# A change to a kernel

A Trainium2 kernel in raw Bass. Each change is traced through the code before it is run; then its result is given, and at the end why.

## The inputs

From the reference program:

~~~python
D_MODEL = 2048
BATCH = 1
SEQ = 256
DEPTH = 1
DEC_BATCH = 8
DEC_SEQ = 4
PAST_LEN = 2048
PAGE_SIZE = 128
N_MEM = 256
D_MIX = D_MODEL
D_A = D_MIX // 4
D_B = D_MIX // 4
D_C = D_MIX // 2
CONV_A_WIDTH = 31
S5_GROUP = 16
S5_GROUPS = D_B // S5_GROUP
S5_STATE = 64
SSD_HEAD_DIM = 64
SSD_HEADS = D_C // SSD_HEAD_DIM
SSD_GROUPS = 2
SSD_HPG = SSD_HEADS // SSD_GROUPS
SSD_STATE = 128
SSD_CONV_WIDTH = 4
SSD_CHUNK = 128
D_XBC = D_C + 2 * SSD_GROUPS * SSD_STATE
D_IN = 2 * D_A + D_B + D_C + D_XBC + SSD_HEADS
IN_SPLITS = (D_A, 2 * D_A, 2 * D_A + D_B, 2 * D_A + D_B + D_C, 2 * D_A + D_B + D_C + D_XBC)
XA_HEADS = 4
XA_HEAD_DIM = D_MODEL // XA_HEADS
D_FF = 5504
FFN_CONV_WIDTH = 3
EPS = 1e-6
kernel_name = "hymba_style_conv_s5_ssd_hybrid_step"
~~~

The reference program's inputs, by name, type and shape:

~~~text
x_prompt: float32 [1, 256, 2048]
x_sample: float32 [8, 4, 2048]
mem_prompt: float32 [1, 256, 2048]
cache_mem_k: float32 [1, 8, 256, 4, 512]
cache_mem_v: float32 [1, 8, 256, 4, 512]
state_conv_a: float32 [1, 8, 30, 512]
state_s5_re: float32 [1, 8, 32, 64]
state_s5_im: float32 [1, 8, 32, 64]
state_conv_c: float32 [1, 8, 3, 1536]
state_ssd: float32 [1, 8, 16, 64, 128]
state_ffn_conv: float32 [1, 8, 2, 5504]
norm_mix_w: float32 [1, 2048]
w_in: float32 [1, 2048, 4112]
conv_a_w: float32 [1, 31, 512]
conv_a_b: float32 [1, 512]
ln_a_w: float32 [1, 512]
ln_a_b: float32 [1, 512]
s5_lam_re: float32 [1, 32, 64]
s5_lam_im: float32 [1, 32, 64]
s5_log_dt: float32 [1, 32]
s5_b_re: float32 [1, 32, 64, 16]
s5_b_im: float32 [1, 32, 64, 16]
s5_c_re: float32 [1, 32, 16, 64]
s5_c_im: float32 [1, 32, 16, 64]
s5_d: float32 [1, 512]
s5_glu_w: float32 [1, 512, 512]
s5_glu_b: float32 [1, 512]
conv_c_w: float32 [1, 4, 1536]
conv_c_b: float32 [1, 1536]
ssd_dt_bias: float32 [1, 16]
ssd_a_log: float32 [1, 16]
ssd_d: float32 [1, 16]
ssd_norm_w: float32 [1, 1024]
w_out: float32 [1, 2048, 2048]
norm_xa_w: float32 [1, 2048]
norm_mem_w: float32 [1, 2048]
xa_wq: float32 [1, 2048, 2048]
xa_wk: float32 [1, 2048, 2048]
xa_wv: float32 [1, 2048, 2048]
xa_wo: float32 [1, 2048, 2048]
norm_ffn_w: float32 [1, 2048]
ffn_w_gate: float32 [1, 2048, 5504]
ffn_w_up: float32 [1, 2048, 5504]
ffn_conv_w: float32 [1, 3, 5504]
ffn_conv_b: float32 [1, 5504]
ffn_w_down: float32 [1, 5504, 2048]
final_norm_w: float32 [2048]
~~~

## The kernel

This version passes the check below. Parts that the changes do not touch are left out, as marked.

~~~python
import math
from contextlib import ExitStack
import concourse.bass as bass
from concourse import mybir
F32 = mybir.dt.float32
F32R = mybir.dt.float32r
ALU = mybir.AluOpType
ACT = mybir.ActivationFunctionType
AX = mybir.AxisListType
P = 128
D = 2048
KT = D // P
NP, NB, NL = 256, 8, 4
NS = NB * NL
T = NP + NS
GW = 512
# ... lines 17 to 23 left out
WC, HC = 4, 3
# ... lines 25 to 28 left out
NH, HP, NST = 16, 64, 128
YT = NH * HP // P
XH, XD = 4, 512
NM = 256
MT = NM // P
FF = 5504
FT = FF // P
# ... lines 36 to 41 left out
GORDER = [2, 0, 1, 5, 6, 7, 3, 4]
GROUP_DT = 8 * GW
SERIES = {
    "act_setup": (("s5_exp", 2), ("s5_sin", 2), ("dt_act", 5), ("s5_bus", 4), ("tap_a", 8), ("s5_gelu", 4),
# ... lines 46 to 59 stand in the diff
}
PLACE = {}
for series, kinds in SERIES.items():
    before = 0
    for kind, count in kinds:
        PLACE[kind] = (series, before)
        before += count
# ... lines 67 to 77 left out
def hymba_step(nc, I, O):
    ctx = ExitStack()
    sems = {}
    def S(name):
        name = PLACE.get(name, (name, 0))[0]
        if name not in sems:
            sems[name] = ctx.enter_context(nc.semaphore(name))
        return sems[name]
    def at(name, count):
        return S(name), count + PLACE.get(name, (name, 0))[1]
    def alloc(stack, name, shape, dt=F32):
        return stack.enter_context(nc.sbuf_tensor(name, shape, dt))
    with ctx:
        def sb(name, shape, dt=F32):
            return alloc(ctx, name, shape, dt)
        ident = sb("ident", [P, P])
# ... lines 94 to 96 left out
        bmask = sb("bmask", [P, NB])
# ... lines 98 to 107 left out
        raw = sb("raw", [P, 4, 1024])
# ... lines 109 to 118 left out
        lev = ExitStack()
# ... lines 120 to 124 left out
        lev.close()
        hhi = sb("hhi", [P, KT, T], F32R)
        hlo = sb("hlo", [P, KT, T], F32R)
        lev = ExitStack()
        xtok = alloc(lev, "xtok", [P, 3, D])
        lev.close()
        lev = ExitStack()
        tabC = alloc(lev, "tabC", [P, SJ, NP])
        tabS = alloc(lev, "tabS", [P, SJ, NP])
        lev.close()
        lev = ExitStack()
# ... lines 136 to 150 stand in the diff
            return room[0:18, :, :].rearrange("p a b -> p (a b)")[:, (r % 8) * 512:(r % 8 + 1) * 512]
        mixers = ExitStack()
        lev = ExitStack()
        hT = alloc(lev, "hT", [P, KT, T])
        lev.close()
        lev = ExitStack()
        memT = alloc(lev, "memT", [P, KT, NM])
        lev.close()
        alloc(mixers, "hT_room", [P, KT, T])
# ... lines 160 to 169 left out
        lev = ExitStack()
# ... lines 171 to 179 left out
        lev = ExitStack()
# ... lines 181 to 197 left out
        lev = ExitStack()
# ... lines 199 to 208 left out
        yo = alloc(lev, "yo", [P, P + NS])
        s0 = alloc(lev, "s0", [P, 2, NB, NST])
        s0T = alloc(lev, "s0T", [P, NB, P])
# ... lines 212 to 228 stand in the diff
        act = alloc(lev, "act", [P, FT, T])
        frow = alloc(lev, "frow", [86, 2, P])
        fprm = alloc(lev, "fprm", [P, 4, FT])
        fhrow = alloc(lev, "fhrow", [16, FF])
        lev.close()
        lev = ExitStack()
# ... lines 235 to 240 left out
        spad = alloc(lev, "spad", [P, 4, NB, NL + 2])
        gs = alloc(lev, "gs", [P, 4, T])
        ahi = alloc(lev, "ahi", [P, 2, T], F32R)
        alo = alloc(lev, "alo", [P, 2, T], F32R)
        lev.close()
        lev = ExitStack()
# ... lines 247 to 256 stand in the diff
        def vsplit(ap, n):
            return ap.rearrange("p (a b) -> p a b", a=n)
        def up_sample(t):
            return v3(up[:, t, UP:UP + NB * US], US)
        def xb(t):
            return xbr_a[:, t, :] if t < 7 else xbr_b[:, t - 7, :]
        def xbr_sample(t):
            return v3(xb(t)[:, XP:XP + NB * XS], XS)
# ... lines 265 to 267 left out
        G_OUT, G_Q, G_O, G_FF = 0, 4, 8, 12
        FPAIRS = FF // GW
        FTAIL = (FF - FPAIRS * GW) // P
        NG_B = G_FF + 2 * FPAIRS + 2
        NB_DOWN = NG_B * 8
        DG = 8
        SQ_AT = FT - DG
        S5_AT = 15
# ... lines 276 to 281 stand in the diff
        w_in = I["w_in"][0]
        rows_of = lambda w: w.rearrange("(s k p) n -> s p k n", k=2, p=P)
        def slab_src(w, s, c0, width):
            return rows_of(w)[s][:, :, bass.ds(c0, width)] if not isinstance(c0, int) \
                else rows_of(w)[s][:, :, c0:c0 + width]
        def slab_dst(slot, width):
            return raw[:, slot, 0:2 * width].rearrange("p (k n) -> p k n", k=2)
        def wait_raw(eng, fill, slot):
            eng.wait_ge(*at(f"raw_loaded{slot}", 16 * (fill + 1)))
# ... lines 291 to 318 left out
        def _(sp):
            for t in range(2):
                sp.dma_start(xtok[:, t, :], I["x_prompt"][0, t * P:(t + 1) * P, :]).then_inc(S("x_loaded"), 16)
            sp.dma_start(xtok[0:NS, 2, :], I["x_sample"].rearrange("b l d -> (b l) d")).then_inc(S("x_loaded"), 16)
            def first_states():
# ... lines 324 to 326 left out
                def hist_load(dst, src):
                    sp.dma_start(dst, src).then_inc(S("hist_loaded"), 16)
# ... lines 329 to 340 left out
            for g, cg_ in enumerate(GORDER):
                for s in range(8):
                    sl = 8 * g + s
                    wait_used_A(sp, sl - 4)
# ... lines 345 to 348 left out
                    if sl == 42:
                        sp.wait_ge(*at("s5_prod", 2 * SJ))
# ... lines 351 to 356 left out
            for g in range(8):
                w = I["xa_wk"][0] if g < 4 else I["xa_wv"][0]
                for s in range(8):
                    sl = NA + 8 * g + s
                    wait_used_A(sp, sl - 4)
                    sp.dma_start(slab_dst(sl % 4, GW), slab_src(w, s, (g % 4) * GW, GW))\
                      .then_inc(S(f"raw_loaded{sl % 4}"), 16)
            def split_group(w, g, c0, width=GW, between=None):
                for s in range(8):
                    if between:
                        between(s)
                    if isinstance(g, int) and g == 0 and s < 4:
                        wait_used_A(sp, NS_B + s - 4)
                    else:
                        sp.wait_ge(*at("w_lo", 8 * g + (s - 3)))
                    sp.dma_start(slab_dst(s % 4, width), slab_src(w, s, c0, width))\
                      .then_inc(S(f"raw_loaded{s % 4}"), 16)
            def four_groups(w, g0):
                loop(sp, 4, lambda i: split_group(w, g0 + i, i * GW))
# ... lines 376 to 404 stand in the diff
                split_group(I["ffn_w_up"][0], G_FF + 1 + 2 * i, i * GW)
            loop(sp, FPAIRS, gate_up)
            split_group(I["ffn_w_gate"][0], G_FF + 2 * FPAIRS, FPAIRS * GW, FTAIL * P)
            split_group(I["ffn_w_up"][0], G_FF + 1 + 2 * FPAIRS, FPAIRS * GW, FTAIL * P)
            wd = I["ffn_w_down"][0].rearrange("(f p) n -> f p n", p=P)
            for half in range(2):
                c0 = half * DG * P
                def down(f, j):
                    sp.wait_ge(*at("w_lo", NB_DOWN + half * FT + f - 3))
                    slot = (NB_DOWN + half * FT + j) % 4
                    src = wd[f, :, c0:c0 + DG * P] if isinstance(f, int) \
                        else wd[bass.ds(f, 1), :, c0:c0 + DG * P].rearrange("a p n -> p (a n)")
                    sp.dma_start(raw[:, slot, :], src).then_inc(S(f"raw_loaded{slot}"), 16)
# ... lines 418 to 423 left out
            for n in range(4):
                for t in range(3):
                    w = P if t < 2 else NS
                    if t == 1:
                        sp.wait_ge(*at("y_read_d", n + 1))
                    else:
                        sp.wait_ge(*at("y_read_a", 2 * n + 1 + t // 2))
                    dst = O["y_prompt"][0, t * P:(t + 1) * P, n * 512:(n + 1) * 512] if t < 2 \
                        else O["y_sample"].rearrange("b l d -> (b l) d")[:, n * 512:(n + 1) * 512]
                    sp.dma_start(dst, yst[0:w, 3 * (n % 2) + t, :]).then_inc(S(f"st_y{n % 2}"), 16)
            for name, n in STORES.items():
                sp.wait_ge(*at(name, 16 * n))
        @block.gpsimd
        def _(pool):
# ... lines 438 to 492 left out
            for i in range(2):
                last = hsr[:, i, :, :].rearrange("p j (b l) -> p b j l", l=NL)[:, :, :, NL - 1]
                pool.tensor_copy(s0s[:, i, :].rearrange("p (b j) -> p b j", j=SJ), last).then_inc(S("s5_fin"), 1)
            me.link(pool.memset(sqt[:, :], 0.0))
            for j in range(YT):
# ... lines 498 to 507 left out
                last = eb[:, P:P + NS].rearrange("p (b l) -> p b l", l=NL)[:, :, NL - 1]
# ... lines 509 to 511 left out
            for j in range(YT):
                pool.wait_ge(*at("gated", j + 1))
                dst = ssq if j < 4 else sqt
# ... lines 515 to 521 left out
            for n, ready in enumerate(("x_out", "x_o", "x_down")):
# ... lines 523 to 527 left out
                if n == 2:
# ... lines 529 to 531 left out
                            pool.tensor_tensor(cg[:, m, :], cg[:, m, :], rstd[:, :], ALU.mult)\
                                .then_inc(S("gate_n"), 1)
                    loop(pool, FPAIRS, pair)
# ... lines 535 to 547 stand in the diff
        @block.tensor
        def _(pe):
            def mm(out, l, r, start=True, stop=True):
                return pe.matmul(out, lhsT=l, rhs=r, start=start, stop=stop)
            pe.wait_ge(*at("consts", 1))
            pe.wait_ge(*at("x_loaded", 48))
            for k in range(KT):
# ... lines 555 to 562 left out
                pe.transpose(bk[:, NP:T], xtok[0:NS, 2, k * P:(k + 1) * P], ident[0:NS, 0:NS]).then_inc(S("s0_t"), 1)
# ... lines 564 to 622 left out
            def export(r):
# ... lines 624 to 634 left out
                else:
# ... lines 636 to 641 left out
                    for t in range(4):
# ... lines 643 to 645 left out
                        else:
                            c0 = (4 * (r - 1) + t) * NB * HC
# ... lines 648 to 661 left out
            def hook_in(x):
# ... lines 663 to 690 left out
                if x == 7:
# ... lines 692 to 694 left out
                    for i in range(4):
                        for t in range(4):
                            src = bpad[:, i, 4 * t:4 * t + 4, :].rearrange("p a b -> p (a b)") if i < 2 \
# ... lines 698 to 700 left out
                if x == 10:
                    pe.wait_ge(*at("s0_turned", 25))
                    pe.wait_ge(*at("in_read", 4))
                    for r in range(4):
                        for i in range(2):
                            for jt in range(4):
                                l, row = s5_lhs(i, 4 * jt + r)
                                c0 = (4 * i + jt) * NS
# ... lines 709 to 813 left out
            def k_turn(g):
                for i in range(2):
# ... lines 816 to 818 left out
                    for d in range(2):
                        for t in range(MT):
                            c0 = g * GW + (2 * i + d) * P
# ... lines 822 to 875 left out
            def gate_sums():
                for g in range(2):
# ... lines 878 to 880 left out
                    mm(B[2 + g][:, 0:T], ones[:, :], (ssq if g == 0 else sqt)[:, :]).then_inc(S("gate_mm"), 1)
# ... lines 882 to 910 left out
            def split_group(g, bank0, bank_free, ready, width=GW, between=None):
                for s in range(8):
                    pe.wait_ge(*at("w_lo", 8 * g + (s + 1)))
                    for m in range(width // P):
                        if s == 0:
                            bank_free(m)
                        for kk in range(2):
                            if m == 0:
                                ready(2 * s + kk)
                            k = 2 * s + kk
                            q = split_mm(B[bank0 + m][:, 0:T], s % 2, kk * width + m * P, hhi[:, k, :], hlo[:, k, :],
                                         s == 0 and kk == 0, s == 7 and kk == 1)
                        if s == 7:
                            q.then_inc(S("b_acc"), 1)
                    if s < 7:
                        q.then_inc(S("b_slab"), 1)
                    if between:
                        between(s)
            def never(_):
                pass
            def four_groups(g0, before, read, ready, between=None):
                split_group(g0, 0, before, ready, between=between)
                with pe.Fori(1, 3) as i:
                    split_group(g0 + i, 0, lambda m: pe.wait_ge(*at(read, 4 * i + (m - 3))), never)
                split_group(g0 + 3, 4, never, never)
            def mean_square(n):
                def after(s):
                    if s == 4:
                        pe.wait_ge(*at("ssq_done", n))
                        mm(B[4][:, 0:T], ones[:, :], ssq[:, :]).then_inc(S("sum_mm"), 1)
                return after
            def ready_cat(k):
                name, n = ("cat_a", k + 1) if k < 4 else ("cat_b", k - 3) if k < 8 else ("cat_c", k - 7)
                pe.wait_ge(*at(name, n))
            def before_out(m):
                pe.wait_ge(*at("kv_read", 16))
                pe.wait_ge(*at("gate_read", 2))
# ... lines 948 to 954 stand in the diff
                    pe.wait_ge(*at("p_exp", n - 1))
                for d in range(4):
                    q = mm(B[n % 2][:, 0:NM], qT[:, 4 * h + d, l * P:(l + 1) * P], kT[:, 4 * h + d, :],
                           d == 0, d == 3)
                q.then_inc(S("scores"), 1)
            def p_turn(n):
                pe.wait_ge(*at("p_norm", n + 1))
# ... lines 962 to 1045 stand in the diff
                if s != 4:
                    return
                pe.wait_ge(*at("ff_rows", 16 * 4))
                for i in range(2):
                    q = pe.transpose(B[5][:, i * 86:(i + 1) * 86], frow[:, i, :], ident[0:86, 0:86])
                q.then_inc(S("ff_t"), 1)
                for r in range(2):
                    lo, hi_ = (0, 32) if r == 0 else (32, FT)
                    for t in range(lo, hi_):
                        q = pe.transpose(B[6 + r][:, (t - lo) * 16:(t - lo + 1) * 16], fhrow[:, t * P:(t + 1) * P],
                                         ident[0:16, 0:16])
# ... lines 1057 to 1061 left out
            split_group(G_FF, 0, lambda m: pe.wait_ge(*at("x_o", 9 + m)), lambda k: pe.wait_ge(*at("hffn", k + 1)),
                        between=mean_square(2))
            split_group(G_FF + 1, 4, before_up, never)
            with pe.Fori(1, FPAIRS) as i:
                split_group(G_FF + 2 * i, 0, lambda m: pe.wait_ge(*at("g_read", 4 * i + (m - 3))), never)
                split_group(G_FF + 1 + 2 * i, 4, lambda m: pe.wait_ge(*at("act", 4 * i + (m - 3))), never)
            split_group(G_FF + 2 * FPAIRS, 0, lambda m: pe.wait_ge(*at("g_read", 4 * FPAIRS + m - 3)), never, FTAIL * P)
            split_group(G_FF + 1 + 2 * FPAIRS, 4, lambda m: pe.wait_ge(*at("act", 4 * FPAIRS + m - 3)), never, FTAIL * P)
# ... lines 1070 to 1077 left out
            for half in range(2):
                base = half * FT
                def down(f, j, first, last):
                    pe.wait_ge(*at("w_lo", NB_DOWN + base + f + 1))
                    pe.wait_ge(*at("a_lo", base + f + 1))
                    slot = (NB_DOWN + base + j) % 2
# ... lines 1084 to 1103 left out
            pe.wait_ge(*at("x_down", KT))
# ... lines 1105 to 1126 left out
        def _(sc_):
# ... lines 1128 to 1135 left out
            for t in range(3):
                w = P if t < 2 else NS
                a(hT[:, :, :].rearrange("p a b -> p (a b)")[0:w, 0:D], xtok[0:w, t, :], ACT.Square,
                  accum_out=xsum[0:w, 0, t:t + 1]).then_inc(S("x_sq"), 1)
# ... lines 1140 to 1213 left out
            for t in range(MT):
                a(zs[:, :, :].rearrange("p a b -> p (a b)")[:, 0:D], mtok[:, t, :], ACT.Square,
                  accum_out=msum[:, t:t + 1]).then_inc(S("mem_sq"), 1)
# ... lines 1217 to 1277 left out
            for k in range(KT):
                sc_.wait_ge(*at("mem_t", k // 2 + 1))
                a(memT[:, k, :], B[(6, 7, 2, 3)[(k // 2) % 4]][:, (k % 2) * NM:(k % 2 + 1) * NM], ACT.Copy,
                  scale=col(C_MEM + k)).then_inc(S("memT"), 1)
# ... lines 1282 to 1301 left out
            def split(g, s, width=GW):
                slot = s % 2
# ... lines 1304 to 1323 left out
            def ssd_a(j):
# ... lines 1325 to 1339 left out
                for i in range(2):
# ... lines 1341 to 1343 left out
                    a(s0T[:, 4 * i:4 * i + 4, :], v3(B[6 + i][:, :], P), ACT.Copy).then_inc(S("s0_T"), 1)
# ... lines 1345 to 1347 left out
            for y in range(NKV):
# ... lines 1349 to 1362 left out
                if y == GATE_AT:
                    for g in range(2):
                        sc_.wait_ge(*at("gate_read", g + 1))
# ... lines 1366 to 1370 left out
                if y == NKV - 1:
                    for j in range(YT):
                        sc_.wait_ge(*at("gate_scaled", j + 1))
                        a(hhi[:, 8 + j, :], zs[:, j, :], ACT.Copy).then_inc(S("cat_c_hi"), 1)
# ... lines 1375 to 1386 left out
            def h_hi(w_col, x_name, k):
                sc_.wait_ge(*at(x_name, k + 1))
                a(hhi[:, k, :], xT[:, k, :], ACT.Copy, scale=col(w_col + k)).then_inc(S("h_hi"), 1)
# ... lines 1390 to 1395 left out
            def first_group_after_norm(n, g, w_col, x_name):
                split(g, 0)
                split(g, 1)
                for k in range(12, KT):
# ... lines 1400 to 1403 left out
            for s in range(2, 8):
                split(G_OUT, s)
            groups_1_to_3(G_OUT, h_hi_early(C_XA, "x_out"))
# ... lines 1407 to 1460 stand in the diff
            sc_.dma_start(frow[0:3 * FT - 86, 1, :], cw[86:3 * FT, :]).then_inc(S("ff_rows"), 16)
            sc_.dma_start(frow[3 * FT - 86:86, 1, :], tiles(I["ffn_conv_b"][0])).then_inc(S("ff_rows"), 16)
            sc_.dma_start(fhrow[:, :], I["state_ffn_conv"][0].rearrange("b r c -> (b r) c"))\
# ... lines 1464 to 1471 left out
            def affine(i, m):
# ... lines 1473 to 1476 left out
                a(cg[:, m, :], gs[:, m, :], ACT.Identity, scale=pcol(2, f), bias=pcol(3, f)).then_inc(S("aff"), 1)
                a(spad[:, m, :, 2:2 + NL], vsplit(gs[:, m, NP:T], NB), ACT.Copy).then_inc(S("aff"), 1)
# ... lines 1479 to 1503 left out
            def gate_rows_out():
                for r in range(11):
                    w = P * (min(4 * r + 4, FT) - 4 * r)
                    sc_.wait_ge(*at("fx_t", r + 1))
                    a(fx(r)[:, 0:w], B[r % 8][0:18, 0:w], ACT.Copy).then_inc(S("fx_read"), 1)
                sc_.wait_ge(*at("fx_read", 11))
                for room, f0, nf in ((kT, 0, 4096), (vtok, 4096, FF - 4096)):
                    rows_ = room[:, :, :].rearrange("p a b -> p (a b)")
                    sc_.dma_start(O["p_ffn_conv"][0, 0][:, f0:f0 + nf], rows_[0:2, 0:nf]).then_inc(S("st_ffn"), 16)
                    sc_.dma_start(O["s_ffn_conv"][0].rearrange("b r n -> (b r) n")[:, f0:f0 + nf],
                                  rows_[2:18, 0:nf]).then_inc(S("st_ffn"), 16)
            for half in range(2):
                base = half * FT
                def down(f, j, turn):
                    n = NB_DOWN + base + j
                    slot = n % 2
# ... lines 1520 to 1524 left out
                    a(whi[:, slot, :], raw[:, n % 4, :], ACT.Copy).then_inc(S("w_hi"), 1)
                    a(ahi[:, slot, :], one(act, f), ACT.Copy).then_inc(S("a_hi"), 1)
# ... lines 1527 to 1542 left out
            for n in range(4):
# ... lines 1544 to 1546 left out
                for t in (0, 2):
                    w = P if t < 2 else NS
                    slot = 3 * (n % 2) + t
# ... lines 1550 to 1552 left out
        def _(v):
# ... lines 1554 to 1584 left out
            tt, ts, stt = v.tensor_tensor, v.tensor_scalar, v.scalar_tensor_tensor
# ... lines 1586 to 1876 left out
            src = B[4][:, 0:9 * NH].rearrange("p (q c h) -> p q c h", q=3, c=3)
            dst = tokT[:, :, :].rearrange("p (q c) h -> p q c h", q=3)
# ... lines 1879 to 1996 left out
            for g in range(2):
# ... lines 1998 to 2000 left out
                ts(rstd[:, :] if g == 0 else hbuf[:, 0, :], B[2 + g][:, 0:T], 1.0 / 512, EPS, ALU.mult, ALU.add)\
                    .then_inc(S("gate_read"), 1)
# ... lines 2003 to 2006 left out
            for j in range(YT):
                stt(zs[:, j, :], zs[:, j, :], col(C_SNW + j), rstd[:, :] if j < 4 else hbuf[:, 0, :],
                    ALU.mult, ALU.mult).then_inc(S("gate_scaled"), 1)
            split(G_OUT, 0)
            split(G_OUT, 1)
            for j in range(YT):
                v.wait_ge(*at("cat_c_hi", j + 1))
                q = tt(hlo[:, 8 + j, :], zs[:, j, :], hhi[:, 8 + j, :].bitcast(F32), ALU.subtract)
                q.then_inc(S("cat_c"), 1)
            v.wait_ge(*at("cat_c", 8))
# ... lines 2017 to 2020 left out
            first_group_after_norm(1, G_Q, C_XA, "hxa", add_out)
            groups_1_to_3(G_Q, q_scale, lambda s: None)
            for m in range(GM):
                q_scale(3, m)
            SCALE = 1.0 / math.sqrt(XD)
            def row_max(src, n, name):
                me.link(v.reduce_max(sm[:, n, 0:1], src, axis=AX.X))
                ts(sm[:, n, 1:2], sm[:, n, 0:1], -SCALE, None, ALU.mult).then_inc(S(name), 1)
# ... lines 2029 to 2092 stand in the diff
                split(G_O, s)
            def ffn_columns():
                v.wait_ge(*at("ff_t", 1))
                v.tensor_copy(fprm[:, :, :], v3(B[5][:, 0:4 * FT], FT)).then_inc(S("ff_cols"), 1)
# ... lines 2097 to 2111 left out
            def taps(i, m):
# ... lines 2113 to 2122 left out
                stt(cs, spad[:, m, :, 1:1 + NL], w1, cs, ALU.mult, ALU.add).then_inc(S("tap_step"), 1)
# ... lines 2124 to 2130 left out
                v.tensor_copy(v3(gc[:, 2:18], 2), spad[:, m, :, NL:NL + 2]).then_inc(S("taps"), 1)
# ... lines 2132 to 2168 left out
            for half in range(2):
                base = half * FT
                def down(f, j):
                    slot = (NB_DOWN + base + j) % 2
# ... lines 2173 to 2199 left out
            for n in range(4):
                slot = 3 * (n % 2) + 1
# ... lines 2202 to 2229 left out
~~~

## The check

Each version is built for the chip and then run in the instruction-level simulator with its race detector on. The run must end, and the outputs must be finite and agree with the reference within bounds. A version can fail by a data race, a semaphore race, a deadlock, NaN or inf, wrong values, a read of memory that it has not written, or a refusal by the build. The simulator fills memory that was never written with NaN and refuses most reads of bytes that still belong to an earlier tile. The race detector takes semaphore waits and drains, with what follows from them, as order. Queue order serves between TensorE's matmuls and transposes, except in the row-tile case below; on another engine it does not order a compute instruction's write after an earlier compute instruction's read, whatever the distance. It also counts as data races, when nothing orders them, two engines on one PSUM bank and 32-partition quadrant, reads included; two matmuls from different row tiles of one tiling mode into one bank and quadrant; and two Pool instructions in which different Q7 cores both read or both write the same 16 partitions, the cores being counted from each operand's start partition. A wait on an engine's compute instruction covers its earlier compute instructions. Most reads of SBUF or PSUM bytes last written under another tensor's name are refused, padding included.

## Change 1, to the kernel above

~~~diff
--- before.py
+++ after.py
@@ -46,14 +46,12 @@
                   ("mem_sq", 2), ("mem_s", 1), ("memn", 2), ("tap_c", 24), ("compact", 3), ("ex_read", 10),
                   ("memT", 16), ("conv_c", 12)),
     "act_mixers": (("conf_sq", 4), ("conf_s", 1), ("conf_silu", 4), ("cat_a_hi", 4), ("gate_s", 2),
-                   ("cat_c_hi", 8), ("qs_hi", 4), ("ps_exp", 1), ("pTs_hi", 4), ("os_hi", 1)),
-    "act_sample": (("kc_hi", 64), ("v_hi", 32)),
-    "dve_sample": (("kc_lo", 64), ("v_lo", 32)),
+                   ("cat_c_hi", 8), ("qm", 2), ("ps_exp", 1), ("pTm_a", 2), ("osum_a", 1), ("os_hi", 1)),
     "dve_setup": (("s5_arg", 2), ("theta", 1), ("bc_padded", 4), ("dt_read", 1), ("dt_dve", 3),
                   ("dt_rows", 1), ("u_done", 8), ("conv_a", 4), ("conv_c_taps", 12)),
     "dve_mixers": (("centred", 4), ("conf_read", 1), ("conf_scaled", 4), ("cat_a", 4), ("tok_read", 3),
-                   ("gate_read", 2), ("gate_scaled", 8), ("cat_c", 8), ("qs_lo", 4), ("s_kept", 8), ("ps_max", 1),
-                   ("ps_norm", 1), ("pTs_lo", 4), ("o_kept", 8), ("os_lo", 1)),
+                   ("gate_read", 2), ("gate_scaled", 8), ("cat_c", 8), ("qm_zero_v", 1), ("ps_max", 1),
+                   ("ps_norm", 1), ("pTm_v", 2), ("osum_v", 1), ("os_lo", 1)),
     "dve_norms": (("hmix", 16), ("hxa", 16), ("hffn", 16), ("hfin", 8)),
     "pe_mixers": (("glu_mm", 4), ("ex_mm", 5), ("conf_mm", 2), ("mem_t", 8), ("tok_mm", 1), ("ps_t", 1),
                   ("os_t", 1)),
@@ -136,15 +134,7 @@
         mtok = alloc(lev, "mtok", [P, MT, D])
         glu_w = alloc(lev, "glu_w", [P, 4, 512])
         lev.close()
-        lev = ExitStack()
-        qs_hi = alloc(lev, "qs_hi", [P, KT, XH, NS], F32R)
-        qs_lo = alloc(lev, "qs_lo", [P, KT, XH, NS], F32R)
-        lev.close()
         kT = sb("kT", [P, KT, NM])
-        lev = ExitStack()
-        pTs_hi = alloc(lev, "pTs_hi", [P, MT, XH, XH, NS], F32R)
-        pTs_lo = alloc(lev, "pTs_lo", [P, MT, XH, XH, NS], F32R)
-        lev.close()
         vtok = sb("vtok", [P, MT, D])
         def fx(r):
             room = kT if r < 8 else vtok
@@ -212,17 +202,24 @@
         bm = alloc(lev, "bm", [NS, NB, NST])
         lev.close()
         mixers.close()
+        lev = ExitStack()
+        qm = alloc(lev, "qm", [P, KT, NB, NS])
+        lev.close()
         whi = sb("whi", [P, 2, 1024], F32R)
         wlo = sb("wlo", [P, 2, 1024], F32R)
         lev = ExitStack()
+        over = ExitStack()
+        osum = alloc(over, "osum", [P, XD])
+        over.close()
         qT = alloc(lev, "qT", [P, KT, T])
-        kv = alloc(lev, "kv", [P, 2, MT, D])
-        kc_hi = alloc(lev, "kc_hi", [P, 2, 4, NM], F32R)
-        kc_lo = alloc(lev, "kc_lo", [P, 2, 4, NM], F32R)
+        kv = alloc(lev, "kv", [P, 3, MT, D])
+        over = ExitStack()
+        pTm = alloc(over, "pTm", [P, MT, NB, P])
+        over.close()
+        kc = alloc(lev, "kc", [P, 4, 2, NM])
         pr = alloc(lev, "pr", [P, 2, NM])
         pT = alloc(lev, "pT", [P, 2, MT, P])
         prs = alloc(lev, "prs", [P, NM])
-        osum = alloc(lev, "osum", [P, XD])
         sm = alloc(lev, "sm", [P, 9, 4])
         lev.close()
         lev = ExitStack()
@@ -247,10 +244,20 @@
         fT = alloc(lev, "fT", [P, KT, T])
         yst = alloc(lev, "yst", [P, 6, 512])
         lev.close()
-        def v_slot(n):
-            if n % 4 < 2:
-                return [x[:, n % 4, :].rearrange("p (t d) -> p t d", t=MT) for x in (whi, wlo)]
-            return [x[:, n % 4 - 2, :, :].rearrange("p (t a) m -> p t (a m)", t=MT) for x in (kc_hi, kc_lo)]
+        CACHE_SLOT = [c % 4 for c in range(2 * NB - 1)] + [0]
+        def cache(c):
+            slot = CACHE_SLOT[c]
+            return kv[:, slot, :, :] if slot < 3 \
+                else raw[:, :, :].rearrange("p a b -> p (a b)").rearrange("p (t d) -> p t d", t=MT)
+        def cache_loaded(c):
+            slot = CACHE_SLOT[c]
+            return S(f"kv_loaded{slot}"), 32 * (CACHE_SLOT[:c].count(slot) + 1)
+        def turned_p(t):
+            flat = pTm[:, t, :, :].rearrange("p b x -> p (b x)")
+            first = flat[:, 0:7 * (P + NL)].rearrange("p (b x) -> p b x", x=P + NL)[:, :, 0:P]
+            src = B[6][:, t * P:(t + 1) * P].rearrange("p (h b l) -> p b h l", h=XH, b=NB)
+            return ((first.rearrange("p b (h c) -> p b h c", c=NS)[:, :, :, 0:NL], src[:, 0:7]),
+                    (pTm[:, t, 7, :].rearrange("p (h c) -> p h c", c=NS)[:, :, NS - NL:NS], src[:, 7]))
         B = [ctx.enter_context(nc.psum_tensor(f"bank{i}", [P, 512], F32)) for i in range(8)]
         def v3(ap, n):
             return ap.rearrange("p (a b) -> p a b", b=n)
@@ -276,6 +283,12 @@
         GLU_AT, EXPORT_AT, CONF_AT = 50, 56, 61
         TOKENS_AT, STATES_AT, CB_AT, SSD_AT, SSD_HALF, SSD_STEP, GATE_AT = 1, 6, 9, 12, 3, 6, 60
         K_TURN_AT = (10, 17, 29, 35)
+        PROMPT_AT, PROMPT_STEP = 16, 6
+        KQ = NB * 4
+        N_IN_K = 3
+        PV_AFTER = {3: (0,), 4: (1, 2), 5: (3,), 6: (4,), 7: (5, 6), 8: (7,)}
+        def prompt_at(q):
+            return divmod(q - PROMPT_AT, PROMPT_STEP)
         def ssd_at(y, first):
             j, r = divmod(y - first, SSD_STEP)
             return j if r == 0 and 0 <= j < YT else None
@@ -376,29 +389,34 @@
             k_rows = I["cache_mem_k"][0].rearrange("b (t p) h d -> b p t (h d)", p=P)
             v_rows = I["cache_mem_v"][0].rearrange("b (t p) h d -> b p t (h d)", p=P)
             four_groups(I["w_out"][0], G_OUT)
-            def load_cache(rows_, b, t):
-                sp.dma_start(kv[:, b % 2, t, :], rows_[b][:, t, :]).then_inc(S(f"kv_loaded{b % 2}"), 16)
+            def load_cache(c, t):
+                sp.dma_start(cache(c)[:, t, :], (k_rows if c < NB else v_rows)[c % NB][:, t, :])\
+                  .then_inc(S(f"kv_loaded{CACHE_SLOT[c]}"), 16)
             def early_cache(s):
                 if s == 0:
                     sp.wait_ge(*at("cat_c", 8))
                     for i in range(2):
                         sp.wait_ge(*at(f"st_ssd{i}", 16 * 4))
                 if s % 2:
-                    load_cache(k_rows, s // 4, (s // 2) % 2)
+                    load_cache(s // 4, (s // 2) % 2)
+            def third_cache(s):
+                if s in (1, 3):
+                    load_cache(2, s // 2)
             split_group(I["xa_wq"][0], G_Q, 0, between=early_cache)
-            with sp.Fori(1, 4) as i:
+            split_group(I["xa_wq"][0], G_Q + 1, GW, between=third_cache)
+            with sp.Fori(2, 4) as i:
                 split_group(I["xa_wq"][0], G_Q + i, i * GW)
-            for b in range(2, NB):
-                sp.wait_ge(*at("kc_t", 8 * (b - 1)))
+            for t in range(MT):
+                sp.wait_ge(*at("w_lo", 8 * (G_Q + 3) + 6 + 2 * t))
+                load_cache(3, t)
+            for c in range(4, 2 * NB):
+                if c < 12:
+                    sp.wait_ge(*at("kc_t", 8 * (c - 3)))
+                else:
+                    sp.wait_ge(*at("pv_sample", c - 11 if c < 15 else 5))
                 for t in range(MT):
-                    load_cache(k_rows, b, t)
-            for b in range(NB):
-                if b < 2:
-                    sp.wait_ge(*at("kc_t", 8 * (NB - 1 + b)))
-                else:
-                    sp.wait_ge(*at("v_lo", XH * (b - 1)))
-                for t in range(MT):
-                    load_cache(v_rows, b, t)
+                    load_cache(c, t)
+            sp.wait_ge(*at("pv_sample", 4))
             four_groups(I["xa_wo"][0], G_O)
             def gate_up(i):
                 split_group(I["ffn_w_gate"][0], G_FF + 2 * i, i * GW)
@@ -535,13 +553,11 @@
                     pair(FPAIRS, FTAIL)
                 squares(ready, KT if n < 2 else DG)
                 if n == 0:
-                    pool.wait_ge(*at("scores", 8))
-                    for pad in (qs_hi, qs_lo):
-                        pool.memset(pad[:, :, :, :].bitcast(F32), 0.0).then_inc(S("pads"), 1)
-                    pool.wait_ge(*at("pv", 8))
+                    pool.wait_ge(*at("q_read", 16))
+                    pool.memset(qm[:, KT // 2:KT, :, :], 0.0).then_inc(S("qm_zero"), 1)
+                    pool.wait_ge(*at("s_scores", KQ))
                     pool.wait_ge(*at("st_kv", 16 * STORES["st_kv"]))
-                    for pad in (pTs_hi, pTs_lo):
-                        pool.memset(pad[:, :, :, :, :].bitcast(F32), 0.0).then_inc(S("pads"), 1)
+                    pool.memset(pTm[:, :, :, :], 0.0).then_inc(S("pTm_zero"), 1)
             pool.wait_ge(*at("ssq_done", 3))
             for k in range(DG):
                 pool.tensor_scalar(xT[:, k, :], xT[:, k, :], col(C_FIN + k), None, ALU.mult).then_inc(S("xw"), 1)
@@ -948,7 +964,6 @@
             four_groups(G_OUT, before_out, "x_out", ready_cat)
             four_groups(G_Q, lambda m: pe.wait_ge(*at("x_out", 9 + m)), "q_read",
                         lambda k: pe.wait_ge(*at("hxa", k + 1)), mean_square(1))
-            pe.wait_ge(*at("q_read", 16))
             def scores(n):
                 h, l = divmod(n, 2)
                 if n >= 2:
@@ -962,84 +977,93 @@
                 if n >= 2:
                     pe.wait_ge(*at("pT", n - 1))
                 for t in range(MT):
-                    q = pe.transpose(B[2 + n % 2][:, t * P:(t + 1) * P], pr[:, n % 2, t * P:(t + 1) * P], ident[:, :])
+                    c0 = (n % 2) * NM + t * P
+                    q = pe.transpose(B[2][:, c0:c0 + P], pr[:, n % 2, t * P:(t + 1) * P], ident[:, :])
                 q.then_inc(S("p_t"), 1)
             def p_values(n):
                 h, l = divmod(n, 2)
                 pe.wait_ge(*at("pT", n + 1))
-                if n >= 2:
-                    pe.wait_ge(*at("o_lo", n - 1))
+                if n >= 1:
+                    pe.wait_ge(*at("o_lo", n))
                 for d in range(4):
                     for t in range(MT):
                         c0 = (4 * h + d) * P
-                        q = mm(B[4 + n % 2][:, d * P:(d + 1) * P], vtok[:, t, c0:c0 + P], pT[:, n % 2, t, :],
+                        q = mm(B[4][:, d * P:(d + 1) * P], vtok[:, t, c0:c0 + P], pT[:, n % 2, t, :],
                                t == 0, t == MT - 1)
                 q.then_inc(S("pv"), 1)
-            def turn_k(u):
-                b, h = divmod(u, XH)
-                if h == 0:
-                    pe.wait_ge(*at(f"kv_loaded{b % 2}", 32 * (b // 2 + 1)))
-                if u >= 2:
-                    pe.wait_ge(*at("kc_lo", 2 * (u - 1)))
+            def turn_k(q):
+                b, d = divmod(q, 4)
+                if d == 0:
+                    pe.wait_ge(*cache_loaded(b))
                 for i in range(2):
-                    for d in range(2):
+                    u = 2 * q + i
+                    if u >= 3:
+                        pe.wait_ge(*at("kc_a", (u - 3) // 2 + 1) if u % 2 else at("kc_v", u // 2 - 1))
+                    for hh in range(2):
                         for t in range(MT):
-                            c0 = (4 * h + 2 * i + d) * P
-                            q = pe.transpose(B[4 + 2 * (u % 2) + i][:, d * NM + t * P:d * NM + (t + 1) * P],
-                                             kv[:, b % 2, t, c0:c0 + P], ident[:, :])
-                    q.then_inc(S("kc_t"), 1)
-            def sample_scores(u):
-                b, h = divmod(u, XH)
-                pe.wait_ge(*at("kc_lo", 2 * u + 2))
-                if h == 0 and b >= 2:
-                    pe.wait_ge(*at("s_kept", b - 1))
-                for d in range(4):
-                    k = 4 * h + d
-                    q = padded_mm(B[b % 2][:, 0:NM], (qs_hi[:, k, :, :], qs_lo[:, k, :, :]),
-                                  (kc_hi[:, u % 2, d, :], kc_lo[:, u % 2, d, :]), k == 0, k == KT - 1)
-                q.then_inc(S("s_scores"), 1)
-            def padded_mm(out, left, right, first, last):
-                left = [x.rearrange("p h t -> p (h t)") for x in left]
-                pe.matmul(out, lhsT=left[0], rhs=right[0], start=first, stop=False)
-                pe.matmul(out, lhsT=left[0], rhs=right[1], start=False, stop=False)
-                return pe.matmul(out, lhsT=left[1], rhs=right[0], start=False, stop=last)
+                            c0 = (4 * (2 * i + hh) + d) * P
+                            x = pe.transpose(B[5 + u % 3][:, hh * NM + t * P:hh * NM + (t + 1) * P],
+                                             cache(b)[:, t, c0:c0 + P], ident[:, :])
+                    x.then_inc(S("kc_t"), 1)
+            def sample_scores(q):
+                b, d = divmod(q, 4)
+                if q == 0:
+                    pe.wait_ge(*at("qm", 2))
+                pe.wait_ge(*at("kc_a", q + 1))
+                pe.wait_ge(*at("kc_v", q + 1))
+                for h in range(XH):
+                    x = pe.matmul(B[3][NS * h:NS * (h + 1), 0:NM], lhsT=qm[:, 4 * h + d, b, :],
+                                  rhs=kc[:, (2 * q + h // 2) % 4, h % 2, :], start=q == 0, stop=q == KQ - 1,
+                                  tile_position=(0, NS * h))
+                x.then_inc(S("s_scores"), 1)
+            def sample_values(b):
+                pe.wait_ge(*cache_loaded(NB + b))
+                for t in range(MT):
+                    for h in range(XH):
+                        x = pe.matmul(B[3][NS * h:NS * (h + 1), 0:XD], lhsT=pTm[:, t, b, NS * h:NS * (h + 1)],
+                                      rhs=cache(NB + b)[:, t, h * XD:(h + 1) * XD],
+                                      start=b == 0 and t == 0, stop=b == NB - 1 and t == MT - 1,
+                                      tile_position=(0, NS * h))
+                x.then_inc(S("pv_sample"), 1)
+            pe.wait_ge(*at("q_read", 12))
             scores(0)
-            for n in range(8 + 1):
+            scores(1)
+            pe.wait_ge(*at("q_read", 16))
+            for q in range(KQ + 1):
+                if q < KQ:
+                    turn_k(q)
+                if q > 0:
+                    sample_scores(q - 1)
+                n, r = prompt_at(q)
+                if r == 2 and n >= 0:
+                    if n > 0:
+                        scores(n + 1)
+                        p_values(n - 1)
+                if r == 4 and n >= 0:
+                    p_turn(n)
+            for n in range(N_IN_K, 8 + 1):
                 if n < 7:
                     scores(n + 1)
-                if n >= 1:
+                if n < 8:
                     p_values(n - 1)
+                if n == N_IN_K:
+                    pe.wait_ge(*at("ps_norm", 1))
+                    for t in range(MT):
+                        x = pe.transpose(B[6][:, t * P:(t + 1) * P], prs[:, t * P:(t + 1) * P], ident[:, :])
+                    x.then_inc(S("ps_t"), 1)
                 if n < 8:
                     p_turn(n)
-            pe.wait_ge(*at("p_exp", 8))
-            pe.wait_ge(*at("o_lo", 8))
-            pe.wait_ge(*at("qs_lo", 4))
-            for u in range(NB * XH + 1):
-                if u < NB * XH:
-                    turn_k(u)
-                if u > 0:
-                    sample_scores(u - 1)
-            pe.wait_ge(*at("ps_norm", 1))
-            pe.wait_ge(*at("pT", 8))
-            for t in range(MT):
-                q = pe.transpose(B[4][:, t * P:(t + 1) * P], prs[:, t * P:(t + 1) * P], ident[:, :])
-            q.then_inc(S("ps_t"), 1)
-            pe.wait_ge(*at("pTs_lo", 4))
-            for b in range(NB):
-                for h in range(XH):
-                    n = XH * b + h
-                    pe.wait_ge(*at("v_lo", n + 1))
-                    if h == 0 and b >= 2:
-                        pe.wait_ge(*at("o_kept", b - 1))
-                    for t in range(MT):
-                        q = padded_mm(B[2 + b % 2][:, 0:XD], (pTs_hi[:, t, h, :, :], pTs_lo[:, t, h, :, :]),
-                                      [x[:, t, :] for x in v_slot(n)],
-                                      h == 0 and t == 0, h == XH - 1 and t == MT - 1)
-                    q.then_inc(S("pv_sample"), 1)
-            pe.wait_ge(*at("o_kept", NB))
+                for b in PV_AFTER[n]:
+                    if b == 0:
+                        pe.wait_ge(*at("pTm_a", 2))
+                        pe.wait_ge(*at("pTm_v", 2))
+                    sample_values(b)
+            p_values(7)
+            pe.wait_ge(*at("osum_a", 1))
+            pe.wait_ge(*at("osum_v", 1))
             for d in range(4):
-                q = pe.transpose(B[4][:, d * P:(d + 1) * P], osum[:, d * P:(d + 1) * P], ident[:, :])
-            q.then_inc(S("os_t"), 1)
+                x = pe.transpose(B[5][:, d * P:(d + 1) * P], osum[:, d * P:(d + 1) * P], ident[:, :])
+            x.then_inc(S("os_t"), 1)
             def ready_o(k):
                 pe.wait_ge(*at("os_lo", 1))
             def ff_columns(s):
@@ -1407,54 +1431,65 @@
             first_group_after_norm(1, G_Q, C_XA, "x_out")
             groups_1_to_3(G_Q, lambda s: None)
             SCALE = 1.0 / math.sqrt(XD)
-            for n in range(8 + 1):
+            def p_exp(n):
+                sc_.wait_ge(*at("p_max", n + 1))
+                if n >= 2:
+                    sc_.wait_ge(*at("p_t", n - 1))
+                a(pr[:, n % 2, :], B[n % 2][:, 0:NM], ACT.Exp, scale=SCALE, bias=sm[:, n, 1:2],
+                  accum_out=sm[:, n, 2:3]).then_inc(S("p_exp"), 1)
+            def p_copy(n):
+                sc_.wait_ge(*at("p_t", n + 1))
+                if n >= 2:
+                    sc_.wait_ge(*at("pv", n - 1))
+                a(pT[:, n % 2, :, :], v3(B[2][:, (n % 2) * NM:(n % 2 + 1) * NM], P), ACT.Copy).then_inc(S("pT"), 1)
+            def o_hi(n):
+                h, l = divmod(n, 2)
+                sc_.wait_ge(*at("pv", n + 1))
+                a(hhi[:, 4 * h:4 * h + 4, l * P:(l + 1) * P], v3(B[4][:, :], P), ACT.Copy).then_inc(S("o_hi"), 1)
+            sc_.wait_ge(*at("qm_zero", 1))
+            sc_.wait_ge(*at("qm_zero_v", 1))
+            q_flat = qm[:, :, :, :].rearrange("p k b n -> p k (b n)")
+            q_new = qT[:, :, NP:T].rearrange("p k (b l) -> p k b l", b=NB)
+            a(q_flat[:, :, 0:7 * (NS + NL)].rearrange("p k (b x) -> p k b x", x=NS + NL)[:, :, :, 0:NL],
+              q_new[:, :, 0:7, :], ACT.Copy).then_inc(S("qm"), 1)
+            a(qm[:, :, 7, NS - NL:NS], q_new[:, :, 7, :], ACT.Copy).then_inc(S("qm"), 1)
+            for q in range(KQ + 2):
+                if q < KQ:
+                    sc_.wait_ge(*at("kc_t", 2 * q + 1))
+                    if q >= 2:
+                        sc_.wait_ge(*at("s_scores", q - 1))
+                    a(kc[:, (2 * q) % 4, :, :], v3(B[5 + (2 * q) % 3][:, :], NM), ACT.Copy).then_inc(S("kc_a"), 1)
+                n, r = prompt_at(q)
+                if n < 0:
+                    continue
+                if r == 0 and n > 0:
+                    p_copy(n - 1)
+                if r == 1:
+                    p_exp(n)
+                if r == 4 and n > 0:
+                    o_hi(n - 1)
+            for n in range(N_IN_K, 8 + 1):
+                if n == N_IN_K:
+                    sc_.wait_ge(*at("ps_max", 1))
+                    a(prs[:, :], B[3][:, 0:NM], ACT.Exp, scale=SCALE, bias=sm[:, 8, 1:2],
+                      accum_out=sm[:, 8, 2:3]).then_inc(S("ps_exp"), 1)
+                p_copy(n - 1)
                 if n < 8:
-                    sc_.wait_ge(*at("p_max", n + 1))
-                    if n >= 2:
-                        sc_.wait_ge(*at("p_t", n - 1))
-                    a(pr[:, n % 2, :], B[n % 2][:, 0:NM], ACT.Exp, scale=SCALE, bias=sm[:, n, 1:2],
-                      accum_out=sm[:, n, 2:3]).then_inc(S("p_exp"), 1)
-                if n >= 1:
-                    o = n - 1
-                    h, l = divmod(o, 2)
-                    sc_.wait_ge(*at("p_t", o + 1))
-                    if o >= 2:
-                        sc_.wait_ge(*at("pv", o - 1))
-                    a(pT[:, o % 2, :, :], v3(B[2 + o % 2][:, 0:NM], P), ACT.Copy).then_inc(S("pT"), 1)
-                    sc_.wait_ge(*at("pv", o + 1))
-                    a(hhi[:, 4 * h:4 * h + 4, l * P:(l + 1) * P], v3(B[4 + o % 2][:, :], P), ACT.Copy)\
-                        .then_inc(S("o_hi"), 1)
-            sc_.wait_ge(*at("pads", 2))
-            for h in range(XH):
-                a(qs_hi[:, 4 * h:4 * h + 4, h, :], qT[:, 4 * h:4 * h + 4, NP:T], ACT.Copy).then_inc(S("qs_hi"), 1)
-            for u in range(NB * XH):
-                for i in range(2):
-                    sc_.wait_ge(*at("kc_t", 2 * u + i + 1))
-                    if u >= 2:
-                        sc_.wait_ge(*at("s_scores", u - 1))
-                    a(kc_hi[:, u % 2, 2 * i:2 * i + 2, :], v3(B[4 + 2 * (u % 2) + i][:, :], NM), ACT.Copy)\
-                        .then_inc(S("kc_hi"), 1)
-            sc_.wait_ge(*at("ps_max", 1))
-            a(prs[:, :], prs[:, :], ACT.Exp, scale=SCALE, bias=sm[:, 8, 1:2],
-              accum_out=sm[:, 8, 2:3]).then_inc(S("ps_exp"), 1)
-            sc_.wait_ge(*at("ps_t", 1))
-            sc_.wait_ge(*at("pads", 4))
-            for h in range(XH):
-                a(pTs_hi[:, :, h, h, :], v3(B[4][:, 0:NM], P)[:, :, NS * h:NS * (h + 1)], ACT.Copy)\
-                    .then_inc(S("pTs_hi"), 1)
-            for b in range(NB):
-                sc_.wait_ge(*at(f"kv_loaded{b % 2}", 32 * ((NB + b) // 2 + 1)))
-                for h in range(XH):
-                    n = XH * b + h
-                    if n >= 4:
-                        sc_.wait_ge(*at("pv_sample", n - 3))
-                    a(v_slot(n)[0], kv[:, b % 2, :, h * XD:(h + 1) * XD], ACT.Copy)\
-                        .then_inc(S("v_hi"), 1)
-            sc_.wait_ge(*at("pv_sample", NB * XH))
+                    p_exp(n)
+                if n == N_IN_K:
+                    sc_.wait_ge(*at("pTm_zero", 1))
+                    sc_.wait_ge(*at("ps_t", 1))
+                    for dst, src in turned_p(0):
+                        a(dst, src, ACT.Copy).then_inc(S("pTm_a"), 1)
+                if n == 8:
+                    sc_.wait_ge(*at("pv_sample", NB))
+                    a(osum[:, 0:NM], B[3][:, 0:NM], ACT.Copy).then_inc(S("osum_a"), 1)
+                o_hi(n - 1)
+            sc_.wait_ge(*at("s_scores", KQ))
             split(G_O, 0)
             sc_.wait_ge(*at("os_t", 1))
             a(hhi[:, :, NP:T].rearrange("p (h d) t -> p h d t", d=4),
-              B[4][:, :].rearrange("p (d h t) -> p h d t", d=4, h=XH), ACT.Copy).then_inc(S("os_hi"), 1)
+              B[5][:, :].rearrange("p (d h t) -> p h d t", d=4, h=XH), ACT.Copy).then_inc(S("os_hi"), 1)
             sc_.wait_ge(*at("os_lo", 1))
             cw = I["ffn_conv_w"][0].rearrange("w (t p) -> (w t) p", p=P)
             sc_.dma_start(frow[:, 0, :], cw[0:86, :]).then_inc(S("ff_rows"), 16)
@@ -2029,64 +2064,58 @@
             def normalise(buf, n, name):
                 me.link(v.reciprocal(sm[:, n, 3:4], sm[:, n, 2:3]))
                 ts(buf, buf, sm[:, n, 3:4], None, ALU.mult).then_inc(S(name), 1)
-            for n in range(8 + 1):
+            def p_max(n):
+                v.wait_ge(*at("scores", n + 1))
+                row_max(B[n % 2][:, 0:NM], n, "p_max")
+            def p_norm(n):
+                v.wait_ge(*at("p_exp", n + 1))
+                normalise(pr[:, n % 2, :], n, "p_norm")
+            def o_lo(n):
+                h, l = divmod(n, 2)
+                v.wait_ge(*at("o_hi", n + 1))
+                tt(hlo[:, 4 * h:4 * h + 4, l * P:(l + 1) * P], v3(B[4][:, :], P),
+                   hhi[:, 4 * h:4 * h + 4, l * P:(l + 1) * P].bitcast(F32), ALU.subtract).then_inc(S("o_lo"), 1)
+            v.memset(qm[:, 0:KT // 2, :, :], 0.0).then_inc(S("qm_zero_v"), 1)
+            for q in range(KQ + 2):
+                if q < KQ:
+                    u = 2 * q + 1
+                    v.wait_ge(*at("kc_t", u + 1))
+                    if q >= 2:
+                        v.wait_ge(*at("s_scores", q - 1))
+                    v.tensor_copy(kc[:, u % 4, :, :], v3(B[5 + u % 3][:, :], NM)).then_inc(S("kc_v"), 1)
+                n, r = prompt_at(q)
+                if n < 0:
+                    continue
+                if r == 1:
+                    p_max(n)
+                if r == 3:
+                    p_norm(n)
+                if r == 5 and n > 0:
+                    o_lo(n - 1)
+            for n in range(N_IN_K, 8 + 1):
+                if n == N_IN_K:
+                    v.wait_ge(*at("s_scores", KQ))
+                    row_max(B[3][:, 0:NM], 8, "ps_max")
                 if n < 8:
-                    v.wait_ge(*at("scores", n + 1))
-                    row_max(B[n % 2][:, 0:NM], n, "p_max")
-                    v.wait_ge(*at("p_exp", n + 1))
-                    normalise(pr[:, n % 2, :], n, "p_norm")
-                if n >= 1:
-                    o = n - 1
-                    h, l = divmod(o, 2)
-                    v.wait_ge(*at("o_hi", o + 1))
-                    tt(hlo[:, 4 * h:4 * h + 4, l * P:(l + 1) * P], v3(B[4 + o % 2][:, :], P),
-                       hhi[:, 4 * h:4 * h + 4, l * P:(l + 1) * P].bitcast(F32), ALU.subtract).then_inc(S("o_lo"), 1)
-            for h in range(XH):
-                v.wait_ge(*at("qs_hi", h + 1))
-                tt(qs_lo[:, 4 * h:4 * h + 4, h, :], qT[:, 4 * h:4 * h + 4, NP:T],
-                   qs_hi[:, 4 * h:4 * h + 4, h, :].bitcast(F32), ALU.subtract).then_inc(S("qs_lo"), 1)
-            def keep(b, name, acc, bank, n):
-                if b == 0:
-                    q = ts(acc, bank[:, 0:n], bmask[:, 0:1], None, ALU.mult)
-                else:
-                    v.wait_ge(*at(name, b))
-                    q = stt(acc, bank[:, 0:n], bmask[:, b:b + 1], acc, ALU.mult, ALU.add)
-                q.then_inc(S(name), 1)
-            def keep_scores(b):
-                v.wait_ge(*at("s_scores", XH * (b + 1)))
-                keep(b, "s_kept", prs[:, :], B[b % 2], NM)
-            def keep_values(b):
-                v.wait_ge(*at("pv_sample", XH * (b + 1)))
-                keep(b, "o_kept", osum[:, :], B[2 + b % 2], XD)
-            for u in range(NB * XH):
-                for i in range(2):
-                    v.wait_ge(*at("kc_hi", 2 * u + i + 1))
-                    half = slice(2 * i, 2 * i + 2)
-                    tt(kc_lo[:, u % 2, half, :], v3(B[4 + 2 * (u % 2) + i][:, :], NM),
-                       kc_hi[:, u % 2, half, :].bitcast(F32), ALU.subtract).then_inc(S("kc_lo"), 1)
-                if u % XH == 1 and u > 1:
-                    keep_scores(u // XH - 1)
-            keep_scores(NB - 1)
-            v.wait_ge(*at("s_kept", NB))
-            row_max(prs[:, :], 8, "ps_max")
-            v.wait_ge(*at("ps_exp", 1))
-            normalise(prs[:, :], 8, "ps_norm")
-            for h in range(XH):
-                v.wait_ge(*at("pTs_hi", 4))
-                tt(pTs_lo[:, :, h, h, :], v3(B[4][:, 0:NM], P)[:, :, NS * h:NS * (h + 1)],
-                   pTs_hi[:, :, h, h, :].bitcast(F32), ALU.subtract).then_inc(S("pTs_lo"), 1)
-            for n in range(NB * XH):
-                b, h = divmod(n, XH)
-                v.wait_ge(*at("v_hi", n + 1))
-                v_hi, v_lo = v_slot(n)
-                tt(v_lo, kv[:, b % 2, :, h * XD:(h + 1) * XD], v_hi.bitcast(F32), ALU.subtract).then_inc(S("v_lo"), 1)
-                if h == 3 and b > 0:
-                    keep_values(b - 1)
-            keep_values(NB - 1)
+                    p_max(n)
+                if n == N_IN_K:
+                    v.wait_ge(*at("ps_exp", 1))
+                    normalise(prs[:, :], 8, "ps_norm")
+                if n < 8:
+                    p_norm(n)
+                if n == N_IN_K:
+                    v.wait_ge(*at("pTm_zero", 1))
+                    v.wait_ge(*at("ps_t", 1))
+                    for dst, src in turned_p(1):
+                        v.tensor_copy(dst, src).then_inc(S("pTm_v"), 1)
+                if n == 8:
+                    v.wait_ge(*at("pv_sample", NB))
+                    v.tensor_copy(osum[:, NM:XD], B[3][:, NM:XD]).then_inc(S("osum_v"), 1)
+                o_lo(n - 1)
             split(G_O, 0)
             v.wait_ge(*at("os_hi", 1))
             tt(hlo[:, :, NP:T].rearrange("p (h d) t -> p h d t", d=4),
-               B[4][:, :].rearrange("p (d h t) -> p h d t", d=4, h=XH),
+               B[5][:, :].rearrange("p (d h t) -> p h d t", d=4, h=XH),
                hhi[:, :, NP:T].bitcast(F32).rearrange("p (h d) t -> p h d t", d=4), ALU.subtract)\
                 .then_inc(S("os_lo"), 1)
             for s in range(1, 7):
~~~

### Trace

1. Hunks in order.
 - Semaphore table: the `qs_*`, `pTs_*`, `kc_hi` and `v_hi` families go. `qm`, `pTm_a`, `pTm_v`, `osum_a`, `osum_v` and `qm_zero_v` come.
 - Buffers: `qm` [P,16,8,32] is placed over `whi`/`wlo`, `osum` over `qT`, `pTm` over `kc`. `kv` grows to three slots.
 - Helpers: `CACHE_SLOT`, `cache`, `cache_loaded`, `turned_p`. `raw` serves as slot 3.
 - SP: caches 0 to 15 load, from cache 3 on with new waits.
 - Pool: memsets of half of `qm` and of all of `pTm`.
 - PE: `turn_k` on banks 5-7, scores and values in bank 3 by column tiles, prompt turns in bank 2, values in bank 4, `ps_t` in bank 6, `os_t` in bank 5.
 - ACT and DVE: copies are divided between them, with prompt work interleaved.

2. Do the overlays fit and change hands safely?
 - `qm` is 16*8*32*4 = 16384 bytes. `whi` plus `wlo` is 2*8192, the same range.
 - DVE zeroes the first half after `q_scale(3, m)`. Pool zeroes the rest after `at("q_read", 16)`, when the Q matmuls are finished.
 - ACT fills `qm` after `qm_zero` and `qm_zero_v`.
 - `split(G_O, 0)` rewrites `whi` after a wait for `s_scores` 32 on ACT, and DVE has the same wait in its `n == N_IN_K` trip.
 - `pTm` is 2*8*128*4 = 8192 bytes, and `kc` is 4*2*256*4 = 8192. Its memset waits for `s_scores` KQ, which follows every `kc` read.
 - `osum` lies over the first 2048 bytes of `qT` (k = 0 and 1). It is written only after `pv_sample` 8, when head 0 has been read. These hold.

3. Does the diagonal fill cover the right bytes?
 - For `qm`, 7*(32+4) = 252 of 256 elements are viewed with pitch 36, so batch b lands at 32b+4b. Batch 7 goes to columns 28:32.
 - For `pTm`, 7*132 = 924 elements give offset 128b+4b+32h. Batch 7 again takes 28:32 of each head.
 - `B[3]` rows are h*32+4b+l, which agrees with the `(h b l)` view. Everything else in both tiles is zeroed.

4. K pipeline on PE: bank `5 + u % 3`.
 - u=3 (odd) reuses u=0: `kc_a` 1. u=4 reuses u=1: `kc_v` 4//2-1 = 1. u=63 reuses u=60: `kc_a` 31, and q=30 is the 31st.
 - `kc` slot (2q)%4 is rewritten at q after `s_scores` q-1, which means scores q-2 are done.
 - ACT and DVE touch the same bank only for u values a multiple of three apart, and PE's reuse waits separate those. No conflict arises here.

5. Column tiles in bank 3: every head has `start=q == 0` on its own 32 partitions. The Trainium skill's PSUM page puts the zero region at bank × written quadrant, so the four starts do not clear one another. The values group starts at b=0, t=0. Before that PE waited for `ps_norm` 1, which follows the `ps_exp` read of bank 3.

6. Cache slots: c=0..14 use c%4, and c=15 uses slot 0.
 - c=4 waits `kc_t` 8, c=11 waits 64.
 - c=12 waits `pv_sample` 1 for c=8. c=15 waits 5 for c=12, which is V batch 4.
 - c=3 goes into `raw` in two halves after `w_lo` +6 and +8, once slabs 4,5 and 6,7 have been consumed.
 - `raw` is reloaded for G_O after `pv_sample` 4, when c=11 is done. Closed.

7. Can the interleave stall?
 - `prompt_at(16)` = (0,0). PE runs `p_turn(0)` at q=20, `scores(2)` and `p_values(0)` at 24, `p_turn(1)` at 26, `scores(3)` and `p_values(1)` at 30, `p_turn(2)` at 32.
 - ACT runs `p_exp(0)` at 17, `p_copy(0)` at 22, `o_hi(0)` at 26, `o_hi(1)` at 32.
 - DVE runs `p_norm(0)` at 19, `p_norm(1)` at 25, `o_lo(0)` at 27, `o_lo(1)` at 33.
 - `p_values(1)` at 30 needs `o_lo` 1 from DVE trip 27, which needs `o_hi` 1 from 26 and `pv` 1 from 24. All lie earlier.
 - Tail n=3: DVE `ps_max`, ACT `ps_exp`, DVE `ps_norm`, PE `ps_t`, then the `pTm` copies, then `sample_values(0)`. At n=8 both readers wait for `pv_sample` 8, and PE gives it before `p_values(7)`. No cycle.

8. Bank 2 holds two halves. Could `p_turn(n)` write one while ACT reads the other? PE runs `p_values(n-1)` first, which waits for `pT` n, so the previous copy is complete.

9. Bank 6 after `ps_t`: who reads it?
 - ACT at n=3: `sc_.wait_ge(*at("ps_t", 1))`, then `turned_p(0)`, with source `B[6][:, 0:128]`.
 - DVE at n=3: `v.wait_ge(*at("ps_t", 1))`, then `turned_p(1)`, with source `B[6][:, 128:256]`.
 - Both sources span all 128 partitions of one 2 KiB bank. Is one held behind the other? DVE's last wait on ACT before its copies is `p_exp` 4, which precedes ACT's `pTm_a` copies. ACT waits for no `pTm_v`; its next DVE-dependent wait comes later. DVE's next ACT wait is `o_hi` 3, after its own copies. `pTm_zero` and `ps_t` release both engines together.
 - Nothing orders the two reads. The PSUM page counts ScalarE-read with VectorE-read on one bank × quadrant as a collision, disjoint columns included. The check does too.

10. The same form recurs at n=8. ACT copies `B[3][:, 0:NM]` and DVE copies `B[3][:, NM:XD]`, both after only `pv_sample` NB. ACT's preceding `p_copy(7)` and DVE's preceding `o_lo(6)` order neither read against the other. This is a second unordered pair.

11. Bank 5 for `os_t`: DVE reads after `os_hi`, so that pair is ordered. Bank 4 is likewise ordered by `o_hi` then `o_lo`.

12. Weighing: arithmetic, slots, overlays and progress hold in the printed lines, and no illegal operand was found. The faults are unordered ACT and DVE reads of one PSUM bank, first bank 6 at `pTm`, then bank 3 at `osum`. They do not depend on values, and the lack of order exists on every schedule. The forecast is a data race, reported first on bank 6.

Verdict before the run: it fails with a data race (chance of passing: 4 in 100).

### Result

The version failed with a data race.

~~~text
PsumBankConflict: PSUM bank conflict (core 0): Activation READ(bank6) and the earlier DVE READ(bank6) both use PSUM bank 6, partitions 0-31, and nothing orders them: the earlier instruction is DVE instruction #1093 and engine Activation is only synchronized with DVE instructions through #1089.
Prior Instruction I-11854 : DVE TensorCopy out=[dt.float32@pTm_set+1948:[[2048, 128], [32, 4], [1, 4]]] in=[dt.float32@bank6_set+156:[[512, 128], [32, 4], [1, 4]]]  update:S[dve_mixers]++1
Current Instruction I-9118 : ACT Activation wait:S[pe_mixers]>=21 out=[dt.float32@pTm_set:[[2048, 128], [132, 7], [32, 4], [1, 4]]] in=[dt.float32@bank6_set:[[512, 128], [4, 7], [32, 4], [1, 4]], 0, 1, 0] func=ActivationFunctionType.Copy  update:S[act_mixers]++1
  Fi
~~~

## Trying a fix

Step 9 found this. ACT's `turned_p(0)` copy I-9118, released by `pe_mixers` 21 (`ps_t` 1), meets DVE's `turned_p(1)` copy I-11854 in bank 6; ACT is synchronized only through #1089, not #1093. Step 10's bank 3 pair needs the same DVE wait on ACT.

~~~diff
--- before.py
+++ after.py
@@ -2107,8 +2107,10 @@
                     v.wait_ge(*at("pTm_zero", 1))
                     v.wait_ge(*at("ps_t", 1))
+                    v.wait_ge(*at("pTm_a", 2))
                     for dst, src in turned_p(1):
                         v.tensor_copy(dst, src).then_inc(S("pTm_v"), 1)
                 if n == 8:
                     v.wait_ge(*at("pv_sample", NB))
+                    v.wait_ge(*at("osum_a", 1))
                     v.tensor_copy(osum[:, NM:XD], B[3][:, NM:XD]).then_inc(S("osum_v"), 1)
                 o_lo(n - 1)
~~~

DVE now reads bank 6 after both ACT copies and bank 3 after ACT's half. ACT reaches `pTm_a` and `osum_a` without needing `pTm_v`, `osum_v` or the `o_lo` behind them, so no cycle arises. No count or buffer changes. The remaining risk is a later fault that the stop at bank 6 hid, in the sample values or the handover to `G_O`; the printed waits show none, so passing is likely. Chance of passing: 85 in 100.

The patched version passed the check.

The pass confirms that with the two waits neither the bank 6 fault nor a deadlock is left. It does not test the bank 3 wait alone, and the patched version was not run on a chip. The patch cures the fault; the overlap of the two engines' half copies is given up. The forecast says ACT reaches `osum_a` "without needing `pTm_v`": false, since `pv_sample` NB follows PE's `at("pTm_v", 2)`. It is false of the `o_lo` behind `pTm_v` too, since PE's `p_values(3)` to `p_values(6)` wait for `o_lo` 3 to 6 before `sample_values(7)`. DVE gives all of these signals before it waits for `osum_a`, so no cycle follows.

## Why change 1 failed

The deciding rule comes from the Trainium skill's PSUM page and the stated check: two engines may not use one bank × 32-partition quadrant unordered, reads included.

Before the change DVE's `pTs_lo` waited for `at("pTs_hi", 4)`, and DVE alone evacuated the sample values, in `keep_values`.

On a chip the results can be wrong if the reads overlap in time: the skill page measured ScalarE-read against VectorE-read at disjoint columns as `PSUM_COLLISION`, mostly with wrong data. This kernel on a chip: not run.

The trace in hindsight. Step 9 decided it, as the message reports. Step 10's second pair, bank 3 at `osum`, is unordered by the same rule; the failing run stopped before a report on it, and the patched version orders it. Recounted: the pitch-36 and pitch-132 fills, `kc_a` 31 for u=63, the `CACHE_SLOT` waits and the trips 17 to 33 agree with the code. The patched version keeps the overlays, cache waits and interleave, so in the simulator the doubts of steps 2 to 8 are settled. The position of the last DVE reads before `qm_zero_v` rested on partly omitted lines.

To carry over. When a PSUM copy is divided between ScalarE and VectorE by columns, check that the two engines work in different banks or different 32-partition quadrants, or that a wait orders them, since disjoint columns of one bank in one quadrant can still collide even when both only read.
